# A change to a kernel

A Trainium2 kernel in raw Bass. Each change is traced through the code before it is run; then its result is given, and at the end why.

## The inputs

From the reference program:

~~~python
D_MODEL = 1024
BATCH = 1
SEQ = 256
DEPTH = 2
DEC_BATCH = 8
DEC_SEQ = 4
PAST_LEN = 2048
PAGE_SIZE = 128
N_EVEN = (DEPTH + 1) // 2
N_ODD = DEPTH // 2
CHUNK = 128
EPS = 1e-6
A_HEADS = 4
A_DK = 128
A_DV = 256
A_WIDTH = A_HEADS * A_DV
B_HEADS = 16
B_HEADDIM = 64
B_WIDTH = B_HEADS * B_HEADDIM
B_GROUPS = 2
B_STATE = 128
B_CONV = 4
B_CONV_DIM = B_WIDTH + 2 * B_GROUPS * B_STATE
C_HEADS = 8
C_DK = 128
C_DV = 256
C_WIDTH = C_HEADS * C_DV
ROPE_BASE = 10000.0
D_FF = 2816
FFN_CONV = 3
A_IN = 2 * A_HEADS * A_DK + A_WIDTH + 2 * A_HEADS + A_WIDTH
B_IN = B_WIDTH + B_CONV_DIM + B_HEADS
EVEN_IN = A_IN + B_IN
EVEN_MIX = A_WIDTH + B_WIDTH
ODD_IN = 2 * C_HEADS * C_DK + 2 * C_WIDTH
kernel_name = 'mlstm_ssd_retention_convffn_hybrid_step'
~~~

The reference program's inputs, by name, type and shape:

~~~text
x_prompt: float32 [1, 256, 1024]
x_sample: float32 [8, 4, 1024]
state_mlstm_C: float32 [1, 8, 4, 128, 256]
state_mlstm_n: float32 [1, 8, 4, 128]
state_mlstm_m: float32 [1, 8, 4]
state_ssd_conv: float32 [1, 8, 3, 1536]
state_ssd_h: float32 [1, 8, 16, 64, 128]
state_ret_S: float32 [1, 8, 8, 128, 256]
state_ffn_conv: float32 [2, 8, 2, 5632]
norm_mix_g: float32 [2, 1024]
norm_ffn_g: float32 [2, 1024]
norm_final_g: float32 [1024]
even_w_in: float32 [1, 1024, 5656]
mlstm_igate_b: float32 [1, 4]
mlstm_fgate_b: float32 [1, 4]
mlstm_norm_g: float32 [1, 1024]
ssd_conv_w: float32 [1, 4, 1536]
ssd_conv_b: float32 [1, 1536]
ssd_dt_bias: float32 [1, 16]
ssd_A_log: float32 [1, 16]
ssd_D: float32 [1, 16]
ssd_norm_g: float32 [1, 1024]
even_w_out: float32 [1, 2048, 1024]
odd_w_in: float32 [1, 1024, 6144]
ret_norm_g: float32 [1, 2048]
odd_w_out: float32 [1, 2048, 1024]
ffn_w_up: float32 [2, 1024, 5632]
ffn_conv_w: float32 [2, 3, 5632]
ffn_conv_b: float32 [2, 5632]
ffn_w_down: float32 [2, 2816, 1024]
~~~

## The kernel

This version passes the check below. Parts that the changes do not touch are left out, as marked.

~~~python
import math
from contextlib import ExitStack
import numpy as np
import concourse.bass as bass
from concourse import mybir
F32 = mybir.dt.float32
F32R = mybir.dt.float32r
ALU = mybir.AluOpType
ACT = mybir.ActivationFunctionType
P = 128
D = 1024
KD = D // P
TP, NB, TS = 256, 8, 4
NS = NB * TS
# ... lines 15 to 18 left out
BH, BP, BG = 16, 64, 2
HG = BH // BG
GW = HG * BP
# ... lines 22 to 27 left out
RING = 4
PAIRS, SI0 = BH // 2, 3
LATE = ((0, 1, 2), (3, 4, 5), (6, 7))
TOGETHER = {"a": 1, "r": 2}
DECAY_DVE = (1, 4)
WARM = 8
# ... lines 34 to 39 stand in the diff
for _n in range(4):
    EVEN += [("v", 2 * _n), ("v", 2 * _n + 1), ("xbc", _n)]
for _h in range(AH):
    EVEN += [("xbc", 4 + 2 * _h), ("xbc", 5 + 2 * _h), ("og", 2 * _h), ("og", 2 * _h + 1)]
EVEN += [("z", i) for i in range(8)]
BODY, FILL = 21, 37
# ... lines 46 to 88 left out
def plan_banks():
# ... lines 90 to 94 left out
    def job(name, by, ring="mix"):
        banks = RINGS[ring]
        use(name, banks[turns[ring] % len(banks)])
        turns[ring] += 1
        JOBS.append((name, by))
# ... lines 100 to 137 left out
    for h in range(AH):
# ... lines 139 to 141 left out
        if 2 < h + 2 < AH:
            job(f"abc{h + 2}", "act", "five")
# ... lines 144 to 151 left out
        job(f"aos{h}", "dve", "five")
        for b in range(4):
            job(f"ass{h}.{b}", "dve", "five")
        tile(T0 + BODY + 4 * h + 3)
        for b in range(4, NB):
# ... lines 157 to 163 stand in the diff
        job(f"xn{i}", "dve", "five")
    turned_back("a", AH - 1, "five")
    for i in range(PAIRS):
        for h in (2 * i + 2, 2 * i + 3):
            if h < BH:
                job(f"sbc{h}", "act", "five")
# ... lines 170 to 176 stand in the diff
            job("si0", "dve", "five")
        if i == SI0 + 1:
            job("sx0", "dve", "five")
        if i >= PAIRS - 3:
            for b in LATE[i - PAIRS + 3]:
# ... lines 182 to 247 left out
CONSTS = {}
_at = 0
for _name, _w in (("ident", P), ("ones", P), ("drop", BLK), ("dist", BLK), ("own", NB * NS), ("mine", NB),
# ... lines 251 to 272 left out
def build(nc, xin, wts, consts, starts, vecs, sconv, fconv, c_in, r_in, h_in,
          y_out, c_out, cp_out, m_out, sconv_out, h_out, hp_out, r_out, rp_out, f_out):
    ctx = ExitStack()
    with ctx:
# ... lines 277 to 354 left out
        cols = even.take("cols", [P, 3, 2 * P])
        adec = even.take("adec", [P, AH, NB])
        sdec = even.take("sdec", [P, NB, BH])
        rowS = even.take("rowS", [P, BLK], F32R)
        cbm0 = even.take("cbm0", [P, BLK])
        identR = even.take("identR", [P, P], F32R)
        foldR = even.take("foldR", [P, NS], F32R)
        drop = nc.alloc_sbuf_tensor_at("drop", [P, BLK], F32R, offset=at_cst + 4 * CONSTS["drop"][0])
        rsm = even.take("rsm", [P, 6, 16])
        rw = Area(conv.at)
        slab = rw.take("slab", [P, 2, T])
        rows = rw.take("rows", [P, 9, T])
        nM = rw.take("nM", [P, T])
        ac = rw.take("ac", [P, T])
        dg = rw.take("dg", [P, NB, BH])
# ... lines 370 to 385 left out
        assert at_cbm1 + 4 * BLK <= att.at
        cbm = [cbm0[:], nc.alloc_sbuf_tensor_at("cbm1", [P, BLK], F32, offset=at_cbm1)[:]]
# ... lines 388 to 390 left out
        E2 = sd.take("E2", [P, 4, BLK])
# ... lines 392 to 415 left out
        def mb(name):
            return banks[BANK[name]]
        def sem(name):
            return ctx.enter_context(nc.semaphore(name))
        resets_in, kgm_ready, cm_ready = sem("resets_in"), sem("kgm_ready"), sem("cm_ready")
        x_in = [sem(f"x_in{i}") for i in range(2)]
        const_in, table_in, vec_in = sem("const_in"), sem("table_in"), sem("vec_in")
        sst_in, fst_in = sem("sst_in"), sem("fst_in")
        raw_in = [sem(f"raw_in{i}") for i in range(RING)]
        st_in = [sem(f"st_in{i}") for i in range(SLOTS)]
        st_out = [sem(f"st_out{i}") for i in range(SLOTS)]
        sts_in = [sem(f"sts_in{i}") for i in range(SSLOTS)]
        sts_out = [sem(f"sts_out{i}") for i in range(SSLOTS)]
        pout_out = [sem(f"pout_out{i}") for i in range(2)]
        pst_out, fout_out, small_out, y_stored = (sem(n) for n in ("pst_out", "fout_out", "small_out", "y_stored"))
        act_step, dve_step, pool_step = sem("act_step"), sem("dve_step"), sem("pool_step")
        hi_ready, lo_ready, mid_read = sem("hi_ready"), sem("lo_ready"), sem("mid_read")
        gemm_done, mix_done = sem("gemm_done"), sem("mix_done")
        gemm_dve, ssq_ready, tap_done = sem("gemm_dve"), sem("ssq_ready"), sem("tap_done")
        mix_act, mix_dve = sem("mix_act"), sem("mix_dve")
        blank = sem("blank")
        x_ready, sq_ready, rstd_ready = sem("x_ready"), sem("sq_ready"), sem("rstd_ready")
        xhi_ready, xlo_ready = sem("xhi_ready"), sem("xlo_ready")
        zeroed, fill_done, tail_done, conv_done = (sem(n) for n in ("zeroed", "fill_done", "tail_done", "conv_done"))
        silu_done, hid_ready, hidhi_ready, hidlo_ready = (sem(n) for n in ("silu_done", "hid_ready", "hidhi_ready", "hidlo_ready"))
        row_dve, row_act, slab_ready = sem("row_dve"), sem("row_act"), sem("slab_ready")
        exp_ready, drop_ready, qm_ready = sem("exp_ready"), sem("drop_ready"), sem("qm_ready")
        var_ready, inv_ready, yn_ready = sem("var_ready"), sem("inv_ready"), sem("yn_ready")
        yhi_ready, ylo_ready = sem("yhi_ready"), sem("ylo_ready")
        xws_ready, e_ready, xw_ready = sem("xws_ready"), sem("e_ready"), sem("xw_ready")
        dec_ready, bm_ready = sem("dec_ready"), sem("bm_ready")
        zq_ready, sq2_ready, srs_ready, yg_ready = (sem(n) for n in ("zq_ready", "sq2_ready", "srs_ready", "yg_ready"))
        rope_ready, y_ready, si_ready = sem("rope_ready"), sem("y_ready"), sem("si_ready")
        ROW = [slice(i * NS, (i + 1) * NS) for i in range(3)]
        QUAD = [slice(i * NS, (i + 1) * NS) for i in range(4)]
        STACK = slice(0, 3 * NS)
        zs_ready = sem("zs_ready")
        rows_hi, parts_ready = sem("rows_hi"), sem("parts_ready")
        PARTS = {"ac": slice(0, 2 * NS), "nM": slice(2 * NS, 4 * NS)}
        SPLITS = ((nM, AH, 2 * NS), (ac, BH, 0))
        PIECES = ((slice(0, TP), slice(0, TP)), (slice(TP, BLK), slice(P, T)))
        kst_hi, klo_ready = sem("kst_hi"), sem("klo_ready")
        vst_hi, vst_ready = sem("vst_hi"), sem("vst_ready")
        xt_ready, xst_hi, bst_hi = sem("xt_ready"), sem("xst_hi"), sem("bst_hi")
# ... lines 460 to 462 left out
            def do(self, ins, s=None):
                s = self.own if s is None else s
                self.count[s.name] = self.count.get(s.name, 0) + 1
                ins.then_inc(s, 1)
                self.last = (s, self.count[s.name])
            def settle(self):
                self.eng.wait_ge(*self.last)
# ... lines 470 to 473 left out
        def wait_job(eng, name):
            eng.wait_ge(mix_done, JOB[name] + 1)
        def wait_empty(eng, name):
            n = JOB[name]
            eng.wait_ge(mix_act if JOBS[n][1] == "act" else mix_dve, JOB_EMPTIED[n])
# ... lines 479 to 517 left out
        def _(sp):
# ... lines 519 to 526 left out
            def load(n):
                if n >= SLOTS:
                    sp.wait_ge(st_out[n % SLOTS], 16 * (n // SLOTS))
                src, w = state_dram(n, False)
                sp.dma_start(state(n)[:, :, 0:w], src).then_inc(st_in[n % SLOTS], 16)
            def heads_a():
                def store(h, x):
# ... lines 534 to 536 left out
                    sp.dma_start(dst, state(n)[:, :, 0:w]).then_inc(st_out[n % SLOTS], 16)
# ... lines 538 to 549 left out
            def heads_r():
                def store(h, x):
# ... lines 552 to 554 left out
                    sp.dma_start(dst, state(n)[:, :, 0:CV]).then_inc(st_out[n % SLOTS], 16)
# ... lines 556 to 586 left out
            sp.dma_start(resets[0:BH], starts).then_inc(resets_in, 16)
# ... lines 588 to 593 left out
            for i in range(SLOTS):
                sp.wait_ge(st_out[i], 16 * len(range(i, 2 * AH, SLOTS)))
# ... lines 596 to 629 left out
        def _(pe):
            mm = nc.tensor.matmul
            def tiles(ts, rhs, operand=None, k0=0, k1=None):
                K = TILES[ts[0]][3]
                k1 = K if k1 is None else k1
                for t in ts:
                    if k0 == 0:
                        claim(t)
                for k in range(k0, k1):
                    if operand is not None:
                        pe.wait_ge(operand[0], operand[1] + k + 1)
                    for t in ts:
                        out = mb(t)[:, 0:T]
# ... lines 643 to 648 left out
                        mm(out, h, xh, start=(k == 0), stop=False)
                        mm(out, h, xl, start=False, stop=False)
                        last = mm(out, lo, xh, start=False, stop=(k == K - 1))
# ... lines 652 to 665 left out
            def claim(key):
# ... lines 667 to 671 left out
                return mb(key)
            def free_bank(name):
                return claim(name)
            def norm(n):
                out = free_bank(f"norm{n}")[:, 0:T]
                pe.wait_ge(ssq_ready, n + 1)
                mm(out, ones, hF[:, 0, :], start=True, stop=True).then_inc(mix_done, 1)
            def operand_of(n):
                return lambda k: (H[n][0][:, k, :], H[n][1][:, k, :])
            def turn(name, src):
# ... lines 682 to 684 left out
                last.then_inc(mix_done, 1)
            def turn_back(name, src):
                out = free_bank(name)
                for g in range(2):
                    nc.tensor.transpose(out[:, g * P:(g + 1) * P], src(g), ident)
                mm(out[:, TP:T], src(2), pick, start=True, stop=True).then_inc(mix_done, 1)
            def scores(out, k, q):
# ... lines 692 to 704 stand in the diff
                    pe.wait_ge(rope_ready, CH + h + 1)
                out = free_bank(f"{kind}sc{h}")
                scores(out, k, q).then_inc(mix_done, 1)
                turn(f"{kind}kn{h}", k)
            def intra_a(h):
# ... lines 710 to 714 left out
                for b in range(NB):
                    n = 2 * h + b // 4
                    pe.wait_ge(st_in[n % SLOTS], 16 * (n // SLOTS + 1))
                    last = mm(out[QUAD[b % 4], 0:w], qTm[:, h % 2, b, :], state(n)[:, b % 4, 0:w],
                              start=(b < 4), stop=(b >= 4))
                last.then_inc(mix_done, 1)
# ... lines 721 to 723 left out
                mm(out[:, 0:w], Sp[:, h % 2, 0:P], values_a(h, 0), start=True, stop=True).then_inc(mix_done, 1)
            def chunk_products_a(h):
                w, s = AV + 1, Sp[:, h % 2, :]
                out = free_bank(f"ao1{h}")
                mm(out[:, 0:w], s[:, P:TP], values_a(h, 0), start=True, stop=False)
                mm(out[:, 0:w], s[:, TP:TP + P], values_a(h, 1), start=False, stop=True).then_inc(mix_done, 1)
                out = free_bank(f"asp{h}")
                wait_empty(pe, f"akn{h}")
                mm(out[:, 0:w], kg[:, h % 2, 0, :], values_a(h, 0), start=True, stop=False)
                mm(out[:, 0:w], kg[:, h % 2, 1, :], values_a(h, 1), start=False, stop=True).then_inc(mix_done, 1)
                if h + 1 < AH:
                    front("a", h + 1, qk_a)
            def sample_out_a(h):
                w = AV + 1
                out = free_bank(f"aos{h}")
                for quad in QUAD:
                    last = mm(out[quad, 0:w], Sp[0:NS, h % 2, TP + P:BLK], values_a(h, 2)[0:NS], start=True, stop=True)
                last.then_inc(mix_done, 1)
            def updates_a(h, bs):
                pe.wait_ge(kgm_ready, h + 1)
                pe.wait_ge(vst_ready, h + 1)
                for b in bs:
                    out = free_bank(f"ass{h}.{b}")
                    mm(out[:, 0:AV + 2], kgm[STACK, b, :], vst[STACK, 0:AV + 2], start=True, stop=True).then_inc(mix_done, 1)
# ... lines 748 to 762 left out
            def gate_columns():
                pe.wait_ge(slab_ready, 1)
                for s in range(2):
                    turn(f"col{s}", slab[:, s, :])
                out = free_bank("adec")
                for h in range(AH):
                    last = mm(out[:, h * NB:(h + 1) * NB], ident[0:AH, h:h + 1].broadcast_to([AH, P]),
                              rsm[0:AH, 2, 0:NB], start=True, stop=True)
                last.then_inc(mix_done, 1)
                out = free_bank("sdec")
                mm(out[:, 0:NB * BH], ones[0:BH, :], dg[0:BH, :, :].rearrange("p b h -> p (b h)"),
                   start=True, stop=True).then_inc(mix_done, 1)
            pe.wait_ge(blank, 1)
            for _ in range(WARM):
                mm(banks[0][:, 0:T], rstd[:, 0:P], rstd[:], start=True, stop=True)
# ... lines 778 to 804 left out
                tiles([t + 2], operand_of(0))
                sample_out_a(h)
                updates_a(h, range(4))
                tiles([t + 3], operand_of(0))
                updates_a(h, range(4, NB))
            def cb(g):
# ... lines 811 to 817 stand in the diff
                    tiles([t], operand_of(0))
                else:
                    out_part("even_out", 0, (t - START["even_out"],), y_even, (ylo_ready, 0) if i == 8 else None)
            filler(0)
            back("a", AH - 2, AH - 2)
            pe.wait_ge(silu_done, 4)
            cb(0)
            for g in range(BG):
                turn(f"bn{g}", xbcT[:, 8 + g, :])
            sbc(0)
            sbc(1)
# ... lines 829 to 833 left out
            def sy(i):
                out = free_bank(f"sy{i}")
                pe.wait_ge(e_ready, 2 * i + 2)
                pair = [(slice(e * BP, (e + 1) * BP), slice((2 * i + e) * BP, (2 * i + e + 1) * BP), E2[:, (2 * i + e) % 4, :])
                        for e in range(2)]
                for half, x, e in pair:
                    mm(out[half, 0:TP], xdt[:, 0, x], e[:, 0:TP], start=True, stop=False)
                for half, x, e in pair:
                    mm(out[half, P:TP], xdt[:, 1, x], e[:, TP:TP + P], start=False, stop=False)
                for half, x, e in pair:
                    last = mm(out[half, TP:T], xdt[0:NS, 2, x], e[0:NS, TP + P:BLK], start=False, stop=True)
                last.then_inc(mix_done, 1)
            def si(g):
                out = free_bank(f"si{g}")
                pe.wait_ge(cm_ready, 1)
                for b in range(NB):
                    n = g * NB + b
                    pe.wait_ge(sts_in[n % SSLOTS], 16 * (n // SSLOTS + 1))
                    last = mm(out[QUAD[b % 4], :], cm[:, g, b, :], sts[n % SSLOTS], start=(b < 4), stop=(b >= 4))
                last.then_inc(mix_done, 1)
            def sx(g):
                out = free_bank(f"sx{g}")
                pe.wait_ge(si_ready, g + 1)
                for i in range(4):
                    last = mm(out[:, i * NS:(i + 1) * NS], itmp[:, i * P:(i + 1) * P], fold, start=True, stop=True)
                last.then_inc(mix_done, 1)
            def sp_(g):
                sl = slice(g * GW, (g + 1) * GW)
                out = free_bank(f"sp{g}")
                mm(out[:, :], bnat[:, 0, g, :], xdt[:, 0, sl], start=True, stop=False)
                mm(out[:, :], bnat[:, 1, g, :], xdt[:, 1, sl], start=False, stop=True).then_inc(mix_done, 1)
            def su(g, b):
                sl = slice(g * GW, (g + 1) * GW)
                out = free_bank(f"su{g}.{b}")
                mm(out[:, :], bm[STACK, b, g, :], xws[STACK, sl], start=True, stop=True).then_inc(mix_done, 1)
            for i in range(PAIRS):
                for h in (2 * i + 2, 2 * i + 3):
                    if h < BH:
                        sbc(h)
                if i + 3 < PAIRS:
                    pe.wait_ge(silu_done, 4 + i + 4)
                    turn(f"xn{i + 3}", xbcT[:, i + 3, :])
                if i == 0:
                    cb(1)
# ... lines 878 to 883 left out
                if i == PAIRS - 3:
# ... lines 885 to 887 left out
                if i >= PAIRS - 3:
                    for b in LATE[i - PAIRS + 3]:
                        su(0, b)
            def sn(g):
                out = free_bank(f"sn{g}")
                for i in range(4):
                    pe.wait_ge(sq2_ready, 4 * g + i + 1)
                    last = mm(out[:, 0:T], ones, xbcT[:, 4 * g + i, :], start=(i == 0), stop=(i == 3))
                last.then_inc(mix_done, 1)
# ... lines 897 to 920 left out
            def intra(h):
# ... lines 922 to 924 left out
                for b in range(NB):
                    n = 2 * hg + b // 4
                    pe.wait_ge(st_in[n % SLOTS], 16 * (n // SLOTS + 1))
                    last = mm(out[QUAD[b % 4], 0:w], qTm[:, hg % 2, b, :], state(n)[:, b % 4, 0:w],
                              start=(b < 4), stop=(b >= 4))
                last.then_inc(mix_done, 1)
# ... lines 931 to 933 left out
                mm(out[:, 0:w], Sp[:, hg % 2, 0:P], rvA[:, h, 0, :], start=True, stop=True).then_inc(mix_done, 1)
            def chunk_products(h):
# ... lines 936 to 938 left out
                mm(out[:, 0:w], s[:, TP:TP + P], rvA[:, h, 1, :], start=False, stop=True).then_inc(mix_done, 1)
# ... lines 940 to 942 left out
                mm(out[:, 0:w], kg[:, hg % 2, 1, :], rvA[:, h, 1, :], start=False, stop=True).then_inc(mix_done, 1)
            def sample_out(h):
# ... lines 945 to 948 left out
                last.then_inc(mix_done, 1)
            def updates(h, ends):
# ... lines 951 to 953 left out
                for b in ends:
# ... lines 955 to 958 left out
                    last.then_inc(mix_done, 1)
# ... lines 960 to 999 left out
        def _(eng):
# ... lines 1001 to 1047 left out
            def weights(kind, h, hg):
# ... lines 1049 to 1051 left out
                if kind == "a":
                    wait_job(eng, f"abc{h}")
# ... lines 1054 to 1112 left out
            def gate_exponentials():
                log_and_exp()
                eng.wait_ge(row_dve, 2)
                for x, n, at in SPLITS:
                    for to, of in PIECES:
                        s.do(act(rowS[at:at + n, to], x[at:at + n, of], ACT.Copy), rows_hi)
                s.do(act(slab[64:64 + AH, 0, :], rows[0:AH, 3, :], ACT.Exp, scale=-1.0))
                s.do(act(slab[32:32 + AH, 0, TP:T], rows[0:AH, 4, TP:T], ACT.Exp))
                s.do(act(rows[0:AH, 5, :], rows[0:AH, 5, :], ACT.Exp))
                s.do(act(rsm[0:AH, 2, 0:NB], rsm[0:AH, 2, 0:NB], ACT.Exp))
                s.do(act(slab[96:96 + BH, 1, :], rows[0:BH, 2, :], ACT.Exp, scale=-1.0))
                s.do(act(slab[64:64 + BH, 1, :], ac[0:BH, :], ACT.Exp))
                s.do(act(rsm[0:BH, 3, 0:NB], smp(ac[0:BH, :])[:, :, TS - 1], ACT.Exp), row_act)
# ... lines 1126 to 1135 left out
            for i in range(KD):
                if i % (KD // 2) == 0:
                    eng.wait_ge(x_in[i // (KD // 2)], 16)
                s.do(act(hH[:, i, :], xT[:, i, :], ACT.Copy, scale=v("norm0", i)), xhi_ready)
# ... lines 1140 to 1148 left out
            s.do(act(rowS[:], const("drop"), ACT.Copy, scale=0.0))
            s.do(act(drop[:], const("drop"), ACT.Copy))
            s.do(act(foldR[:], fold, ACT.Copy))
            s.do(act(identR[:], ident, ACT.Copy), drop_ready)
            def finish(t):
                kind, i = TILES[t][1:3]
                if kind == "gates":
                    log_and_exp()
                    eng.wait_ge(row_dve, 1)
                    s.do(act(rows[0:AH, 3, :], rows[0:AH, 3, :], ACT.Exp))
                    s.do(act(rows[0:BH, 4, :], rows[0:BH, 4, :], ACT.Exp))
                    s.do(act(rsm[0:BH, 5, 0:1], v("alog", p=BH), ACT.Exp))
                    s.settle()
                    s.do(act(rows[0:AH, 3, :], rows[0:AH, 3, :], ACT.Ln, bias=1.0))
                    s.do(act(rows[0:BH, 4, :], rows[0:BH, 4, :], ACT.Ln, bias=1.0), row_act)
# ... lines 1164 to 1178 left out
            s.do(act(vst[STACK, AV + 1:AV + 2], ones[STACK, 0:1], ACT.Copy, scale=0.0))
# ... lines 1180 to 1188 left out
            for h in range(AH):
# ... lines 1190 to 1195 left out
                product(f"aoi{h}", num[:, h % 2, 2, 0:AV + 1], cols[:, 2, 32 + h:33 + h])
# ... lines 1197 to 1205 left out
                product(f"asp{h}", pout[:, h % 2, 0:AV + 1])
                if h:
                    wait_job(eng, f"ass{h - 1}.{NB - 1}")
                for row in ROW[0:2]:
                    s.do(act(vst[row, 0:AV + 1], values_a(h, 2)[0:NS], ACT.Copy), vst_hi)
# ... lines 1211 to 1221 stand in the diff
                    wait_job(eng, f"sy{(h - 4) // 2}")
                b, x = mb(f"sbc{h}"), E2[:, h % 4, :]
                c = P + h
                s.do(act(x[:, 0:TP], b[:, 0:TP], ACT.Exp, bias=cols[:, 0, c:c + 1]))
                s.do(act(x[:, TP:TP + P], b[:, TP:TP + P], ACT.Exp, bias=cols[:, 1, c:c + 1]))
                s.do(act(x[0:NS, TP + P:BLK], b[0:NS, TP + P:BLK], ACT.Exp, bias=cols[0:NS, 2, c:c + 1]), mix_act)
            t = T0 + FILL
            step_a(t)
# ... lines 1230 to 1236 stand in the diff
                s.do(act(bnat[:, 0:2, g, :], b[:, 0:TP].rearrange("p (g n) -> p g n", g=2), ACT.Copy))
                s.do(act(bst[ROW[0], g, :], b[0:NS, TP:TP + P], ACT.Copy), bst_hi)
                s.do(act(bst[ROW[2], g, :], b[0:NS, TP:TP + P], ACT.Copy), bst_hi)
                s.do(act(bnat[0:NS, 2, g, :], b[0:NS, TP:TP + P], ACT.Copy), mix_act)
            back("a", AH - 2, y_even)
            for i in (3, 4):
                eng.wait_ge(st_out[i], 16)
            decays(0)
            decays(1)
            inverse(AH - 1)
            for i in range(PAIRS):
                split(place(t + 2 + i, 0)[0] + 3)
                for h in (2 * i + 2, 2 * i + 3):
                    if h < BH:
# ... lines 1251 to 1258 stand in the diff
                        s.do(act(xws[row, :], xt[0:NS, :], ACT.Copy), xst_hi)
            split(E_OUT + 2 + 3)
            for i in range(8):
                wait_tile_empty(eng, T0 + FILL + i)
                s.do(act(zT[:, i, :], zT[:, i, :], ACT.Silu), zs_ready)
            log_and_exp()
            def group_scale(g):
# ... lines 1266 to 1269 left out
                s.do(act(rst2[:, g, :], mb(f"sn{g}")[:, 0:T], ACT.Ln, scale=1.0 / GW, bias=eps), mix_act)
                s.settle()
                s.do(act(rst2[:, g, :], rst2[:, g, :], ACT.Exp, scale=-0.5), srs_ready)
# ... lines 1273 to 1278 left out
            for g in range(BG):
                wait_job(eng, f"sp{g}")
                s.do(act(pst[:, g, :], mb(f"sp{g}")[:, :], ACT.Copy), mix_act)
# ... lines 1282 to 1303 left out
            for h in range(CH):
# ... lines 1305 to 1322 left out
                for row in ROW[0:2]:
                    s.do(act(vst[row, 0:CV], rvA[0:NS, h, 2, :], ACT.Copy), vst_hi)
# ... lines 1325 to 1339 left out
        def _(eng):
            s = Steps(eng, dve_step)
            do, settle = s.do, s.settle
            ts, tt, stt = nc.vector.tensor_scalar, nc.vector.tensor_tensor, nc.vector.scalar_tensor_tensor
            copy = nc.vector.tensor_copy
# ... lines 1345 to 1353 left out
            def low(n, i):
                eng.wait_ge(xhi_ready, KD * n + i + 1)
                hi, lo = H[n]
                do(stt(out=lo[:, i, :], in0=xT[:, i, :], scalar=v(f"norm{n}", i), in1=hi[:, i, :].bitcast(F32),
                       op0=ALU.mult, op1=ALU.subtract), xlo_ready)
            def out_tiles(phase, n):
                for i in range(KD):
# ... lines 1361 to 1363 left out
                    do(tt(xT[:, i, :], mb(t)[:, 0:T], xT[:, i, :], ALU.add), gemm_dve)
# ... lines 1365 to 1380 left out
            def turned(name, dst):
# ... lines 1382 to 1384 left out
                do(copy(dst(2, NS), b[0:NS, TP:TP + P]), mix_dve)
            def column(s_, i, g):
                n = NS if g == 2 else P
                return cols[0:n, g, P * s_ + i:P * s_ + i + 1]
            def front(kind, h, hg):
                sl = hg % 2
                if kind == "a":
                    wait_empty(eng, f"abc{h}")
# ... lines 1393 to 1395 left out
                b = mb(f"{kind}sc{h}")
                do(stt(out=Sp[:, sl, 0:TP + P], in0=b[:, 0:TP + P], scalar=KSCALE, in1=E[:, sl, 0:TP + P],
                       op0=ALU.mult, op1=ALU.mult))
                do(stt(out=Sp[0:NS, sl, TP + P:BLK], in0=b[0:NS, TP + P:BLK], scalar=KSCALE,
                       in1=E[0:NS, sl, TP + P:BLK], op0=ALU.mult, op1=ALU.mult), mix_dve)
            def statistics(kind, h, hg):
# ... lines 1402 to 1406 left out
                if kind == "a":
                    den = num[:, sl, :, AV]
                    do(stt(out=sm[:, 0, :], in0=den, scalar=-1.0, in1=den, op0=ALU.mult, op1=ALU.max))
# ... lines 1410 to 1412 left out
                if kind == "a":
                    do(tt(sm[:, 1, :], sm[:, 0, :], cols[:, :, 64 + h], ALU.max))
# ... lines 1415 to 1420 left out
                else:
                    settle()
                    do(copy(sm[:, 4, :], mv[:, :, 1]), var_ready)
            def normalise(kind, h, hg):
# ... lines 1425 to 1428 left out
                else:
                    do(copy(sm[:, 7, :], sm[:, 6, :]))
                settle()
                for g in range(3):
                    do(ts(num[:, sl, g, 0:CV], num[:, sl, g, 0:CV], mv[:, g, 0:1], sm[:, 7, g:g + 1],
                          ALU.subtract, ALU.mult), yn_ready if g == 2 else None)
            def back(kind, h):
                for i in range(2):
# ... lines 1437 to 1444 left out
                    do(stt(out=yF[:, n % 2, :], in0=mb(f"{kind}yt{n}")[:, 0:T], scalar=gain, in1=gate,
                           op0=ALU.mult, op1=ALU.mult), mix_dve)
            def convolve(n, x, width, taps):
                eng.wait_ge(tap_done, n + 1)
                y = cy[:, n % 4, 0:width]
                for j in range(1, len(taps)):
                    if j > 1:
                        settle()
                    do(stt(out=y, in0=x[:, j:j + width], scalar=taps[j], in1=y, op0=ALU.mult, op1=ALU.add),
# ... lines 1454 to 1469 left out
            a4, b16 = slice(0, AH), slice(0, BH)
            li, fx, dx, f3, d4, lf, dt = (rows[a4, 0, :], rows[a4, 1, :], rows[b16, 2, :], rows[a4, 3, :],
                                          rows[b16, 4, :], rows[a4, 5, :], rows[b16, 6, :])
            a, cum, M, ends = slab[a4, 0, :], rows[a4, 8, :], rows[a4, 1, :], rsm[a4, 0, 0:NB + 1]
            def gate_inputs(t):
                b = mb(t)
# ... lines 1476 to 1478 left out
                do(tt(dx, b[64:64 + BH, 0:T], rstd[b16], ALU.mult), gemm_dve)
                settle()
                do(ts(li, li, v("igb", p=AH), None, ALU.add))
                do(ts(fx, fx, v("fgb", p=AH), None, ALU.add))
                do(ts(dx, dx, v("dtb", p=BH), None, ALU.add))
                settle()
                do(stt(out=f3, in0=fx, scalar=-1.0, in1=fx, op0=ALU.mult, op1=ALU.min))
                do(stt(out=d4, in0=dx, scalar=-1.0, in1=dx, op0=ALU.mult, op1=ALU.min), row_dve)
            def gate_sums():
                eng.wait_ge(row_act, 1)
                do(stt(out=lf, in0=fx, scalar=0.0, in1=f3, op0=ALU.min, op1=ALU.subtract))
                do(stt(out=dt, in0=dx, scalar=0.0, in1=d4, op0=ALU.max, op1=ALU.add))
                settle()
                do(copy(slab[32:32 + BH, 1, :], dt))
                do(ts(rows[b16, 7, :], dt, rsm[b16, 5, 0:1], -1.0, ALU.mult, ALU.mult))
                settle()
                kp, dp = resets[:, 0, :], resets[:, 1, :]
                eng.wait_ge(resets_in, 16)
                scan = nc.vector.tensor_tensor_scan
                do(scan(out=cum, data0=kp[a4], data1=lf, initial=0.0, op0=ALU.mult, op1=ALU.add))
                do(scan(out=ac[b16, :], data0=kp[b16], data1=rows[b16, 7, :], initial=0.0, op0=ALU.mult, op1=ALU.add))
                settle()
                do(ts(slab[b16, 1, :], ac[b16, :], -1.0, None, ALU.mult))
                do(tt(a, li, cum, ALU.subtract))
                settle()
                do(copy(li, a))
                settle()
                first = smp(li)[:, :, 0]
                do(tt(first, first, m0, ALU.max))
                settle()
                do(scan(out=M, data0=dp[a4], data1=li, initial=0.0, op0=ALU.add, op1=ALU.max))
                settle()
            def gate_logs():
                do(copy(ends[:, 0:1], M[:, TP - 1:TP]))
                do(copy(ends[:, 1:NB + 1], smp(M)[:, :, TS - 1]))
                do(ts(nM[2 * NS:2 * NS + AH, :], M, -1.0, None, ALU.mult))
                do(tt(rows[a4, 3, :], cum, M, ALU.add))
                settle()
                do(copy(rsm[a4, 1, 0:1], rows[a4, 3, TP - 1:TP]))
                do(copy(rsm[a4, 1, 1:NB + 1], smp(rows[a4, 3, :])[:, :, TS - 1]))
                do(tt(smp(rows[a4, 4, :]), bc(m0, 2, TS), smp(M), ALU.subtract))
                do(ts(rows[a4, 5, 0:TP], a[:, 0:TP], ends[:, 0:1], None, ALU.subtract))
                do(tt(smp(rows[a4, 5, :]), smp(a), bc(ends[:, 1:NB + 1], 2, TS), ALU.subtract))
                do(tt(rsm[a4, 2, 0:NB], m0, ends[:, 1:NB + 1], ALU.subtract))
                do(ts(rows[b16, 2, 0:TP], ac[b16, 0:TP], ac[b16, TP - 1:TP], None, ALU.subtract))
                do(tt(smp(rows[b16, 2, :]), smp(ac[b16, :]), bc(smp(ac[b16, :])[:, :, TS - 1], 2, TS), ALU.subtract), row_dve)
            def gate_slab():
                eng.wait_ge(row_act, 2)
                do(ts(slab[96:96 + AH, 0, :], rows[a4, 5, :], KSCALE, None, ALU.mult))
                do(tt(dg[b16], bc(rsm[b16, 3, 0:NB], 2, BH), bc(ident[b16, 0:BH], 1, NB), ALU.mult), slab_ready)
            def gate_columns():
                for c in range(2):
                    wait_job(eng, f"col{c}")
                    at = P + 64 if c else 32
                    wide = BH if c else AH
                    for quad in QUAD[1:]:
                        do(copy(cols[quad, 2, at:at + wide], mb(f"col{c}")[0:NS, TP + at % P:TP + at % P + wide]))
                    turned(f"col{c}", lambda g, p: cols[0:p, g, c * P:(c + 1) * P])
                wait_job(eng, "adec")
                do(copy(adec[:], mb("adec")[:, 0:AH * NB].rearrange("p (h b) -> p h b", h=AH)), mix_dve)
                wait_job(eng, "sdec")
                do(copy(sdec[:], mb("sdec")[:, 0:NB * BH].rearrange("p (b h) -> p b h", b=NB)), mix_dve)
# ... lines 1541 to 1574 left out
            def sample_out_a(h):
# ... lines 1576 to 1578 left out
                do(tt(x, mb(f"aos{h}")[:, 0:AV + 1], x, ALU.add), mix_dve)
            def updates_a(h, bs):
                for b_ in bs:
                    wait_job(eng, f"ass{h}.{b_}")
                    x = state(2 * h + b_ // 4)[:, b_ % 4, 0:AV + 1]
                    do(stt(out=x, in0=x, scalar=adec[:, h, b_:b_ + 1], in1=mb(f"ass{h}.{b_}")[:, 0:AV + 1],
                           op0=ALU.mult, op1=ALU.add), mix_dve)
# ... lines 1586 to 1617 left out
                sample_out_a(h)
                updates_a(h, range(4))
            step_a(T0 + FILL)
            updates_a(AH - 1, range(4, NB))
            statistics("a", AH - 1, AH - 1)
# ... lines 1623 to 1628 stand in the diff
                dtc = cols[:, :, P + 32 + 2 * i:P + 32 + 2 * i + 2]
                do(tt(xdt[:, 0:2, i * P:(i + 1) * P].rearrange("p g (h e) -> p g h e", h=2),
                      b[:, 0:TP].rearrange("p (g h e) -> p g h e", g=2, h=2), bc(dtc[:, 0:2, :], 3, BP), ALU.mult))
                do(tt(xdt[0:NS, 2, i * P:(i + 1) * P].rearrange("p (h e) -> p h e", h=2),
                      b[0:NS, TP:TP + P].rearrange("p (h e) -> p h e", h=2), bc(dtc[0:NS, 2, :], 2, BP), ALU.mult), mix_dve)
# ... lines 1634 to 1636 left out
            def si(g):
                wait_job(eng, f"si{g}")
                r3 = lambda a: a.rearrange("p (h e) -> p h e", h=HG)
                if g:
                    settle()
                do(tt(r3(itmp[:, :]), r3(mb(f"si{g}")[:, :]),
                      bc(cols[:, 2, P + 64 + g * HG:P + 64 + (g + 1) * HG], 2, BP), ALU.mult), mix_dve)
                settle()
                eng.sem_inc(si_ready, 1)
            def sx(g):
# ... lines 1647 to 1649 left out
                do(tt(y, mb(f"sx{g}")[:, 0:4 * NS].rearrange("p (i t) -> p i t", i=4), y, ALU.add), mix_dve)
            def su(g, b_):
                x = sts[(g * NB + b_) % SSLOTS]
                if g and b_ in DECAY_DVE:
                    x3 = x.rearrange("p (h e) -> p h e", h=HG)
                    do(tt(x3, x3, bc(sdec[:, b_, g * HG:(g + 1) * HG], 2, BP), ALU.mult))
# ... lines 1656 to 1660 left out
                do(tt(x, mb(f"su{g}.{b_}")[:, :], x, ALU.add), mix_dve)
            for i in range(PAIRS + 1):
                if i < PAIRS:
                    t = T0 + FILL + 2 + i
                    if t <= START["even_out"]:
                        evacuate(t - 1)
                    split(place(t, 0)[0] + 3)
# ... lines 1668 to 1678 stand in the diff
                    wait_job(eng, f"sy{m}")
                    do(stt(out=xbcT[:, m, :], in0=xbcT[:, m, :], scalar=v("D", m), in1=mb(f"sy{m}")[:, 0:T],
# ... lines 1681 to 1686 stand in the diff
                    do(tt(xt[0:NS, :].rearrange("p (h e) -> p h e", h=BH), xdt[0:NS, 2, :].rearrange("p (h e) -> p h e", h=BH),
                          bc(cols[0:NS, 2, P + 96:P + 96 + BH], 2, BP), ALU.mult), xt_ready)
                    si(0)
                if i == SI0 + 2:
                    sx(0)
                if i > PAIRS - 3:
                    for b_ in LATE[i - PAIRS + 2]:
                        su(0, b_)
            split(E_OUT + 2 + 3)
            for g in range(2):
                x = xdt[:, g, :].rearrange("p (h e) -> p h e", h=BH)
                do(tt(x, x, bc(cols[:, g, P + 96:P + 96 + BH], 2, BP), ALU.mult), xw_ready if g else None)
# ... lines 1699 to 1702 left out
            def group_norm(g):
                eng.wait_ge(srs_ready, g + 1)
                for i in range(4 * g, 4 * g + 5):
                    if i < 4 * g + 4:
                        do(stt(out=zT[:, i, :], in0=zT[:, i, :], scalar=v("sg", i), in1=rst2[:, g, :],
# ... lines 1708 to 1735 left out
            def evacuate_odd(t):
                kind, i = TILES[t][1:3]
                if kind in ("rq", "rk"):
# ... lines 1739 to 1742 left out
                    b = mb(t)
# ... lines 1744 to 1757 left out
            def sample_out(h):
# ... lines 1759 to 1761 left out
                do(tt(x, mb(f"ros{h}")[:, 0:CV], x, ALU.add), mix_dve)
            def updates(h, ends):
                for b_ in ends:
                    wait_job(eng, f"rss{h}.{b_}")
                    x = state(2 * (AH + h) + b_ // 4)[:, b_ % 4 - 1:b_ % 4 + 1, 0:CV]
                    do(stt(out=x, in0=x, scalar=math.exp(LOG_GAMMA[h] * TS),
                           in1=mb(f"rss{h}.{b_}")[:, 0:2 * CV].rearrange("p (m w) -> p m w", m=2),
                           op0=ALU.mult, op1=ALU.add), mix_dve)
# ... lines 1770 to 1813 left out
        def _(eng):
            s = Steps(eng, pool_step)
            do, settle = s.do, s.settle
            tt, copy = nc.gpsimd.tensor_tensor, nc.gpsimd.tensor_copy
# ... lines 1818 to 1958 left out
            for i in (3, 4):
                eng.wait_ge(st_out[i], 16)
# ... lines 1961 to 1997 left out
            for i in range(SLOTS):
                eng.wait_ge(st_out[i], 16 * len(range(i, 2 * (AH + CH), SLOTS)))
# ... lines 2000 to 2043 left out
def starts():
# ... lines 2045 to 2047 left out
    drop = -1e30 * first
    drop[0] = 0
# ... lines 2050 to 2137 left out
~~~

## The check

Each version is built for the chip and then run in the instruction-level simulator with its race detector on. The run must end, and the outputs must be finite and agree with the reference within bounds. A version can fail by a data race, a semaphore race, a deadlock, NaN or inf, wrong values, a read of memory that it has not written, or a refusal by the build. The simulator fills memory that was never written with NaN and refuses most reads of bytes that still belong to an earlier tile. The race detector takes semaphore waits and drains, with what follows from them, as order. Queue order serves between TensorE's matmuls and transposes, except in the row-tile case below; on another engine it does not order a compute instruction's write after an earlier compute instruction's read, whatever the distance. It also counts as data races, when nothing orders them, two engines on one PSUM bank and 32-partition quadrant, reads included; two matmuls from different row tiles of one tiling mode into one bank and quadrant; and two Pool instructions in which different Q7 cores both read or both write the same 16 partitions, the cores being counted from each operand's start partition. A wait on an engine's compute instruction covers its earlier compute instructions. Most reads of SBUF or PSUM bytes last written under another tensor's name are refused, padding included.

## Change 1, to the kernel above

~~~diff
--- before.py
+++ after.py
@@ -34,6 +34,8 @@
 SLOTS = 5
 SSLOTS = 11
 BLK = 2 * P + P + NS
+HUGE = 3e38
+MASKED = ((slice(0, P), slice(0, TP + P)), (slice(0, NS), slice(TP + P, BLK)))
 LOG_GAMMA = [math.log1p(-2.0 ** (-5.0 - h)) for h in range(CH)]
 XORDER = (8, 9, 10, 11, 0, 1, 2, 3, 4, 5, 6, 7)
 EVEN = [("q", i) for i in range(AH)] + [("gates", 0)] + [("k", i) for i in range(AH)]
@@ -157,7 +159,8 @@
             job(f"ass{h}.{b}", "dve", "five")
     tile(T0 + FILL)
     turned_back("a", AH - 2, "five")
-    for name in ("cb0", "bn0", "bn1", "sbc0", "sbc1"):
+    job("cb0", "dve", "five")
+    for name in ("bn0", "bn1", "sbc0", "sbc1"):
         job(name, "act", "five")
     tile(T0 + FILL + 1)
     for i in range(3):
@@ -170,7 +173,7 @@
         if i + 3 < PAIRS:
             job(f"xn{i + 3}", "dve", "five")
         if i == 0:
-            job("cb1", "act", "five")
+            job("cb1", "dve", "five")
         tile(T0 + FILL + 2 + i)
         job(f"sy{i}", "dve", "five")
         if i == SI0:
@@ -692,13 +695,14 @@
                 mm(out[:, 0:TP], k[:, 0:P], q[:, 0:TP], start=True, stop=True)
                 mm(out[:, TP:TP + P], k[:, P:TP], q[:, P:TP], start=True, stop=True)
                 return mm(out[0:NS, TP + P:BLK], k[:, TP:T], q[:, TP:T], start=True, stop=True)
-            def log_rows(name, part, h):
+            def log_rows(name, part, h, masked):
                 out = free_bank(name)
                 one = foldR[part, h:h + 1].broadcast_to([2 * NS, P])
-                mm(out[:, 0:BLK], identR[:], drop[:], start=True, stop=False)
-                mm(out[:, 0:BLK], one, rowS[part], start=False, stop=True).then_inc(mix_done, 1)
+                if masked:
+                    mm(out[:, 0:BLK], identR[:], drop[:], start=True, stop=False)
+                mm(out[:, 0:BLK], one, rowS[part], start=not masked, stop=True).then_inc(mix_done, 1)
             def row_max(h):
-                log_rows(f"abc{h}", PARTS["nM"], h)
+                log_rows(f"abc{h}", PARTS["nM"], h, True)
             def front(kind, h, qk):
                 q, k = qk(h)
                 if kind == "r":
@@ -811,7 +815,7 @@
                 out = free_bank(f"cb{g}")
                 scores(out, xbcT[:, 8 + g, :], xbcT[:, 10 + g, :]).then_inc(mix_done, 1)
             def sbc(h):
-                log_rows(f"sbc{h}", PARTS["ac"], h)
+                log_rows(f"sbc{h}", PARTS["ac"], h, False)
             def filler(i):
                 t = T0 + FILL + i
                 if t < START["even_out"]:
@@ -1211,11 +1215,6 @@
                 step_a(t + 3)
                 if h + 1 < AH:
                     keys("a", h + 1, h + 1)
-            def masked_scores(g):
-                wait_job(eng, f"cb{g}")
-                b = mb(f"cb{g}")
-                s.do(act(cbm[g][:, 0:TP + P], b[:, 0:TP + P], ACT.Copy))
-                s.do(act(cbm[g][0:NS, TP + P:BLK], b[0:NS, TP + P:BLK], ACT.Copy), mix_act)
             def decays(h):
                 wait_job(eng, f"sbc{h}")
                 if h >= 4:
@@ -1230,7 +1229,6 @@
             gates_and_inputs((2 * AH - 2, 2 * AH - 1), (XB - 2, XB - 1))
             eng.wait_ge(tail_done, XB)
             split(last_chunk(t + 1) + 3)
-            masked_scores(0)
             for g in range(BG):
                 wait_job(eng, f"bn{g}")
                 b = mb(f"bn{g}")
@@ -1251,8 +1249,6 @@
                         decays(h)
                 if i == 0:
                     back("a", AH - 1, y_even)
-                    eng.wait_ge(st_out[2], 32)
-                    masked_scores(1)
                 if i == 4:
                     eng.wait_ge(xt_ready, 1)
                     for row in ROW[0:2]:
@@ -1623,6 +1619,14 @@
             step_a(T0 + FILL + 1)
             back("a", AH - 2)
             normalise("a", AH - 1, AH - 1)
+            def masked_scores(g):
+                wait_job(eng, f"cb{g}")
+                b = mb(f"cb{g}")
+                for part in MASKED:
+                    do(stt(out=cbm[g][part], in0=drop[part].bitcast(F32), scalar=-1.0, in1=b[part],
+                           op0=ALU.is_ge, op1=ALU.mult), mix_dve if part[0].stop == NS else None)
+                settle()
+            masked_scores(0)
             def xn(i):
                 wait_job(eng, f"xn{i}")
                 b = mb(f"xn{i}")
@@ -1668,11 +1672,9 @@
                 for h in (2 * i, 2 * i + 1):
                     if h < BH:
                         wait_empty(eng, f"sbc{h}")
-                        if h == HG:
-                            wait_empty(eng, "cb1")
                         x, c = E2[:, h % 4, :], cbm[h // HG]
-                        for part in ((slice(0, P), slice(0, TP + P)), (slice(0, NS), slice(TP + P, BLK))):
-                            do(tt(x[part], x[part], c[part], ALU.mult),
+                        for part in MASKED:
+                            do(stt(out=x[part], in0=x[part], scalar=HUGE, in1=c[part], op0=ALU.min, op1=ALU.mult),
                                e_ready if part[0].stop == NS else None)
                 if i:
                     m = i - 1
@@ -1681,6 +1683,9 @@
                            op0=ALU.mult, op1=ALU.add), mix_dve)
                 if i + 3 < PAIRS:
                     xn(i + 3)
+                if i == 0:
+                    eng.wait_ge(st_out[2], 32)
+                    masked_scores(1)
                 if i == SI0 + 1:
                     settle()
                     eng.wait_ge(small_out, 32)
~~~

### Trace

1. Hunks in order.
 - Constants: `HUGE = 3e38` and `MASKED`, two parts: rows 0:128 by columns 0:384, rows 0:32 by columns 384:416.
 - `plan_banks`: `cb0` and `cb1` become "dve" jobs, still on ring "five" in the same places.
 - PE `log_rows`: gains `masked`; `sbc` loses the `identR`/`drop` matmul and starts with the `rowS` one.
 - ACT: `masked_scores` and its two calls go, with `wait_ge(st_out[2], 32)` and two `mix_act` increments.
 - DVE: a new `masked_scores` reads `drop` and the `cb` bank, writes `cbm[g]`, increments `mix_dve`. It is called after `normalise("a", AH - 1, ...)` and at the end of trip i=0.
 - DVE: the E2 product becomes `min HUGE` then `mult`; the `cb1` wait goes.

2. Arithmetic. Does the mask still remove what it removed? Formerly `identR.T @ drop` added `drop[p, t]` to `sbc`, so Exp gave 0 there. Now `(drop >= -1.0) * cb` gives 1·cb where drop is 0 and 0·cb where drop is hugely negative. The partition and column indices are the same [P, BLK] layout, so mask orientation is kept. The definition of the constant itself is left out, but it served as an additive log mask, so it is 0 or very negative.

3. Unmasked exponent. In the forbidden triangle `ac[t] - ac[s]` is positive and can be hundreds, so Exp in `decays` can give +inf in E2. Does inf·0 make NaN? `stt(... scalar=HUGE, in1=c, op0=ALU.min, op1=ALU.mult)` takes min(inf, 3e38) = 3e38 first, then 3e38·0 = 0. 3e38 is below the fp32 maximum of about 3.4e38. Allowed entries have a decay at most about 1, so min leaves them alone. The 32-column sample block is handled by the second part, and cross-sample entries there are zeroed by the same test. `sy` reads only `e[:, 0:TP]`, `e[:, TP:TP + P]` and `e[0:NS, TP + P:BLK]`, all rewritten. An inf thus lives only in E2 between ACT and DVE; the check speaks of outputs being finite. Some risk remains if an intermediate is inspected.

4. PSUM accumulation in `sbc`. With `masked` False, `start=not masked` is True and `stop=True`: a single matmul of K=64, output 128 partitions by 416 columns. The first-matmul flag overwrites and clears the bank's bits, as the Trainium skill's PSUM page says of `first_mm`. Stale data cannot be added. For `abc` the flags are True/False then False/True, as before. Only one matmul writes a `sbc` bank, so no row-tile pair arises inside the job.

5. Operand legality. `drop[part].bitcast(F32)` is SBUF, `b[part]` is PSUM: one PSUM input, within the VectorE rule on the PSUM page. In the E2 product both inputs are SBUF and start at partition 0, so the two-quadrant hang does not apply. `hi[:, i, :].bitcast(F32)` already appears as an `stt` operand in `low`. Indexing `cbm[g]` by a tuple of slices was done in the old E2 loop (`c[part]`). Nothing here is refused.

6. Who writes `drop` before DVE reads it? ACT: `s.do(act(drop[:], const("drop"), ACT.Copy))`, under the name `drop`, early in its stream. DVE then passes `eng.wait_ge(row_act, 1)` in `gate_sums`, and that increment is issued by ACT later, in `finish` for the gates. A wait on an engine's compute instruction covers its earlier compute instructions, so the read is ordered and the name matches. Nothing in the diff overwrites `drop`, and `sbc15` used it later than the last new read.

7. Bank turns and counts. `JOB_EMPTIED` counts DVE's emptyings in JOBS order.
 - Plan: ayt of head 2 (two jobs), cb0, bn0, bn1, sbc0, sbc1, xn0..2, ayt of head 3, then for i=0: sbc2, sbc3, xn3, cb1, sy0; for i=1: sbc4, sbc5, xn4, sy1.
 - DVE prints: `back("a", AH - 2)`, normalise, `masked_scores(0)`, then xn and the left-out calls; trip 0: xn3, cb1; trip 1: sy0, xn4.
 - DVE's subsequence matches: cb0 after ayt of head 2 and before xn0; xn3, cb1, sy0, xn4. A middle trip, i=4, has no cb job and its job order is unchanged. On the last, i=8, only sy7 and later work remain.
 ACT drops both increments together with both jobs, so its counts also agree. The increment falls on the second part (`part[0].stop == NS`), after both reads; the first part goes to `dve_step`, and a wait on the later instruction covers it.

8. Deadlock around cb0. DVE reaches it only after `normalise`, which needs ACT's `inverse(AH - 1)`. ACT gets there after bn0, bn1, decays(0), decays(1). Five banks back from sbc0 is the first ayt of head 2, from sbc1 the second; DVE empties both in `back("a", AH - 2)` before normalise. The first job that needs cb0's bank is xn0, five later, and none of ACT's steps up to `inverse` need xn0. PE waits at xn0 until DVE empties cb0; the chain ends.

9. Deadlock around cb1. Five before cb1 is the first ayt of head 3, before the loop in the plan; sy1 is the first user of cb1's bank. DVE in trip 0 does h=0,1, then xn3, then waits `st_out[2]` for 32. Slot 2 holds n=2 and n=7; 32 means both stored. State 7 is finished by `updates_a(AH - 1, range(4, NB))`, earlier on DVE. SP's exact waits are left out, but the state's printed producer is already past. sy0 needs `e_ready` 2, given before this wait.

10. cbm1's bytes. Is the moved write still behind the state store? DVE now has the `st_out[2]` wait directly in front of `masked_scores(1)`, so the DMA's read of slot 2 has ended. The third store on that semaphore, n=12, follows later DVE updates, so it cannot meet the 32 early. What did ACT lose? Its next printed new-buffer write, `xws` at i=4, waits `xt_ready`, which DVE signals after trip 0's wait; E2 has its own waits on slots 3 and 4. Buffers in left-out lines cannot be read.

11. Ordering inside DVE. Can the E2 product read `cbm` before it lands? `settle()` ends `masked_scores`, and waits for the `mix_dve` count of its last write; cbm0 is read at i=0, cbm1 first at h=8, i=4. So removing `wait_empty(eng, "cb1")` loses nothing. E2 itself is still read after `wait_empty(eng, f"sbc{h}")`, and ACT's rewrite of a slot still waits `sy`. PSUM reads by DVE follow `wait_job`, and the next PE claim waits `mix_dve`; no other engine now reads the scores of a cb job.

12. Weighing. No printed line yields a fault. The riskiest new access is the DVE write of `cbm[1]` over the slot of state 7, closed by `eng.wait_ge(st_out[2], 32)`; next comes the transient inf in E2, closed by `op0=ALU.min` with `HUGE`. The remaining doubt is the unseen SP order and any inspection of intermediate inf. The forecast is that the version passes.

Verdict before the run: it passes the check (chance of passing: 82 in 100).

### Result

The version produced NaN or inf.

~~~text
NonfiniteError: dt.float32@bank7_set:[[512, 128], [1, 256]]_acted has 58 nonfinite elements, 0.177001953125%
~~~

## Trying a fix

Step 3 found it and left inspection as a doubt. `acted`, [128, 256], matches the `x[:, 0:TP]` Exp in `decays`; 58 of 32768 elements is 0.177%. The set-off is `sbc` passing `False`. The exponent must be bounded before all three Exp writes; the DVE `min` is too late.

~~~diff
--- before.py
+++ after.py
@@ -1222,7 +1222,10 @@
                 b, x = mb(f"sbc{h}"), E2[:, h % 4, :]
                 c = P + h
-                s.do(act(x[:, 0:TP], b[:, 0:TP], ACT.Exp, bias=cols[:, 0, c:c + 1]))
-                s.do(act(x[:, TP:TP + P], b[:, TP:TP + P], ACT.Exp, bias=cols[:, 1, c:c + 1]))
-                s.do(act(x[0:NS, TP + P:BLK], b[0:NS, TP + P:BLK], ACT.Exp, bias=cols[0:NS, 2, c:c + 1]), mix_act)
+                parts = ((slice(0, P), slice(0, TP)), (slice(0, P), slice(TP, TP + P)), (slice(0, NS), slice(TP + P, BLK)))
+                for g, part in enumerate(parts):
+                    s.do(act(x[part], b[part], ACT.Relu, scale=-1.0, bias=cols[part[0], g, c + BH:c + BH + 1]))
+                s.settle()
+                for g, part in enumerate(parts):
+                    s.do(act(x[part], x[part], ACT.Exp, scale=-1.0), mix_act if g == 2 else None)
             t = T0 + FILL
             step_a(t)
@@ -1240,4 +1243,7 @@
             for i in (3, 4):
                 eng.wait_ge(st_out[i], 16)
+            s.do(act(cols[:, 0:2, P + BH:P + 2 * BH], cols[:, 0:2, P:P + BH], ACT.Copy, scale=-1.0))
+            s.do(act(cols[0:NS, 2, P + BH:P + 2 * BH], cols[0:NS, 2, P:P + BH], ACT.Copy, scale=-1.0))
+            s.settle()
             decays(0)
             decays(1)
~~~

`Relu` holds `ac[s] - ac[t]` at or above 0, so every Exp result is at most 1 while allowed entries keep their value. The mask stays with DVE and each job still gives one `mix_act`. The negated columns take `P + BH` to `P + 2 * BH`, between the printed groups; a left-out use of them, or a table choice that disfavours `Relu`, is the main risk. No tile is added. A pass is likely. Chance of passing: 82 in 100.

The patched version passed the check.

The run confirms the cure: with the argument bounded by Relu, no Exp overflows; the patched version was not run on a chip. The copied columns and the Relu passes passed only together, so neither is proven alone. The patch gives up the single ACT pass per part of `decays`, with a `settle()` between the passes, and leaves `op0=ALU.min` with `HUGE` idle. The mask product stays on DVE, and PE keeps one matmul per `sbc` job.

## Why change 1 failed

The deciding rule comes from the message, which refuses an activation result and not an output. Before the change the `identR`/`drop` matmul put a hugely negative number on every forbidden entry before Exp, so Exp gave 0 there; the lines that set the constant are left out, and its size is inferred from its use. On a chip, min and then multiplication by 0 should likely give 0, so probably only the checker objects; this was not run.

The trace in hindsight. Step 3 went wrong. It found the overflow, "Exp in `decays` can give +inf in E2", and then closed it with the `min` and with "the check speaks of outputs being finite". The check also lists "NaN or inf" among the failures without limiting it to outputs. Applying that to the instruction that first makes the inf would have been enough.

Step 12 repeated the doubt as "any inspection of intermediate inf", but ranked the write of `cbm[1]` above it and still forecast a pass. Its sentence "No printed line yields a fault" is false: the printed Exp lines in `decays`, fed by the unmasked `sbc`, make the inf. That step also states as fact that `cbm[1]` lies over the slot of state 7; the printed lines show only the `st_out[2]` wait, and the lines that set `at_cbm1` are left out.

The bank counts of steps 7 to 9 agree with the printed job order, and the patched version keeps that order.

To carry over. When an additive mask before Exp is replaced by a multiplicative one after it, bound the argument of Exp on the masked entries too if it can grow large enough to overflow: a clamp on the result comes too late where the check inspects values on the way.
